# A change to a kernel

A Trainium2 kernel in Tile. Each change is traced through the code before it is run; then its result is given, and at the end why.

## The inputs

From the reference program:

~~~python
D_MODEL = 1024
BATCH = 1
SEQ = 1024
DEPTH = 1
D_MIX = D_MODEL
D_CONV = D_MIX // 2
D_RET = D_MIX - D_CONV
N_RET_HEADS = 4
RET_HEAD_DIM = D_RET // N_RET_HEADS
CONV_WIDTH = 31
CHUNK = 128
D_FF = ((8 * D_MODEL // 3 + 255) // 256) * 256
D_PLE = 256
ROPE_BASE = 10000.0
EPS = 1e-6
D_IN = 2 * D_CONV + 4 * D_RET
kernel_name = "hymba_conformer_retention_block"
_drawn_inputs = setup_inputs
def setup_inputs(seed: int = 0) -> dict:
    key = jax.random.key(seed)
    ks = jax.random.split(key, 20)
    f32 = jnp.float32
    def nrm(k, shape, scale):
        return jax.random.normal(k, shape, f32) * scale
    def gain(k, shape):
        return 1.0 + 0.01 * jax.random.normal(k, shape, f32)
    L = DEPTH
    return {
        "x": nrm(ks[0], (BATCH, SEQ, D_MODEL), 1.0),
        "p": nrm(ks[1], (DEPTH, BATCH, SEQ, D_PLE), 1.0),
        "mix_pre_norm": gain(ks[2], (L, D_MODEL)),
        "w_in": nrm(ks[3], (L, D_MODEL, D_IN), D_MODEL ** -0.5),
        "conv_dw_w": nrm(ks[4], (L, CONV_WIDTH, D_CONV), CONV_WIDTH ** -0.5),
        "conv_dw_b": nrm(ks[5], (L, D_CONV), 0.01),
        "conv_ln_w": gain(ks[6], (L, D_CONV)),
        "conv_ln_b": nrm(ks[7], (L, D_CONV), 0.01),
        "w_out": nrm(ks[8], (L, D_MIX, D_MODEL), D_MIX ** -0.5),
        "mix_post_norm": gain(ks[9], (L, D_MODEL)),
        "ffn_pre_norm": gain(ks[10], (L, D_MODEL)),
        "w_ffn_gate": nrm(ks[11], (L, D_MODEL, D_FF), D_MODEL ** -0.5),
        "w_ffn_up": nrm(ks[12], (L, D_MODEL, D_FF), D_MODEL ** -0.5),
        "w_ffn_down": nrm(ks[13], (L, D_FF, D_MODEL), D_FF ** -0.5),
        "ffn_post_norm": gain(ks[14], (L, D_MODEL)),
        "w_ple_gate": nrm(ks[15], (L, D_MODEL, D_MODEL), D_MODEL ** -0.5),
        "w_ple_proj": nrm(ks[16], (L, D_PLE, D_MODEL), D_PLE ** -0.5),
        "ple_post_norm": gain(ks[17], (L, D_MODEL)),
    }
def setup_inputs(seed=0):
    import zlib
    import numpy as np
    out = dict(_drawn_inputs(seed))
    spreads = {}
    factors = {'mix_pre_norm': 12.188,
     'conv_dw_b': 15.701,
     'conv_ln_w': 36.962,
     'conv_ln_b': 38.432,
     'mix_post_norm': 32.619,
     'ffn_pre_norm': 39.768,
     'ffn_post_norm': 175.449,
     'ple_post_norm': 200.0}
    for name, (base, spread) in spreads.items():
        noise = np.random.default_rng([zlib.crc32(name.encode()), seed]).standard_normal(out[name].shape)
        drawn = base * np.exp(spread * noise) if base else spread * noise
        out[name] = __import__('jax').numpy.asarray(drawn.astype(out[name].dtype))
    for name, factor in factors.items():
        out[name] = (out[name] * factor).astype(out[name].dtype)
    return out
~~~

## The kernel

This version passes the check below.

~~~python
import math
from contextlib import ExitStack
import concourse.bass as bass
import concourse.tile as tile
from concourse import mybir
from concourse._compat import with_exitstack
F32 = mybir.dt.float32
F32R = mybir.dt.float32r
AF = mybir.ActivationFunctionType
ALU = mybir.AluOpType
P = 128
S = 1024
D = 1024
NT = S // P
KC = D // P
HALF = 512
NC = 4
NH = 4
TAPS = 31
DFF = 2816
NM = DFF // P
NH_D = NM // 2
EPS = 1e-6
WARM = 15
GAMMA = [1.0 - 2.0 ** (-5.0 - h) for h in range(NH)]
V_CW = 0
V_CB = NC * TAPS
V_LW = V_CB + NC
V_LB = V_LW + NC
V_MW = V_LB + NC
V_N = V_MW + KC
C_ID = 0
C_TRI = P
C_GP = 2 * P
C_GK = C_GP + NH
C_GQ = C_GK + NH
C_GQ2 = C_GQ + NH
C_MH = C_GQ2 + NH
C_N = C_MH + NT
@with_exitstack
def block_kernel(ctx: ExitStack, tc: tile.TileContext, a, out):
    nc = tc.nc
    const = ctx.enter_context(tc.tile_pool(name="const", bufs=1))
    wp = ctx.enter_context(tc.tile_pool(name="wp", bufs=4))
    io = ctx.enter_context(tc.tile_pool(name="io", bufs=3))
    act = ctx.enter_context(tc.tile_pool(name="act", bufs=9))
    sm = ctx.enter_context(tc.tile_pool(name="sm", bufs=4))
    ps_b = ctx.enter_context(tc.tile_pool(name="ps_b", bufs=4, space=bass.MemoryType.PSUM))
    ps_m = ctx.enter_context(tc.tile_pool(name="ps_m", bufs=4, space=bass.MemoryType.PSUM))
    dram = ctx.enter_context(tc.tile_pool(name="dram", bufs=1, space=bass.MemoryType.DRAM))
    def bank(pool=None):
        pool = pool or ps_m
        nm = "bb" if pool is ps_b else "mb"
        return pool.tile([P, HALF], F32, name=nm, tag=nm)
    def tmp():
        return io.tile([P, HALF], F32, name="tmp", tag="tmp", bufs=3)
    def wb_half(name, c):
        w = io.tile([P, HALF], F32, name="wbh", tag="wbh", bufs=1)
        bcast_row(w, a[name][c * HALF:(c + 1) * HALF])
        return w
    def ring(name):
        return wp.tile([P, S], F32R, name=name, tag="w", bufs=9)
    def small(n=1, name="st", bufs=6):
        return sm.tile([P, n], F32, name=name, tag=f"{name}{n}", bufs=bufs)
    def slot(dt, name):
        return act.tile([P, 4 * S], dt, name=name, tag="act")
    def rows(t):
        return [t[:, i * S:(i + 1) * S] for i in range(4)]
    def halves(t):
        return t.rearrange("p (k x) -> p k x", k=KC)
    def f32(t):
        return t.bitcast(F32)
    cst = const.tile([P, C_N], F32, name="cst")
    vec = const.tile([P, V_N], F32, name="vec")
    junk = const.tile([P, HALF], F32, name="junk")
    ssa = const.tile([P, NT], F32, name="ssa")
    ident = cst[:, C_ID:C_ID + P]
    tri = cst[:, C_TRI:C_TRI + P]
    def split(dst_hi, dst_lo, src, pool_lo=False):
        nc.scalar.copy(out=dst_hi, in_=src)
        eng = nc.gpsimd if pool_lo else nc.vector
        eng.tensor_tensor(out=dst_lo, in0=src, in1=f32(dst_hi), op=ALU.subtract)
    def mm3(ps, sh, sl, mh, ml, first, last, again=False):
        nc.tensor.matmul(ps, lhsT=sh, rhs=mh, start=first, stop=False, skip_group_check=again)
        nc.tensor.matmul(ps, lhsT=sh, rhs=ml, start=False, stop=False, skip_group_check=again)
        nc.tensor.matmul(ps, lhsT=sl, rhs=mh, start=False, stop=last, skip_group_check=again)
    def load_split(src, dst_hi, dst_lo, pool_lo=False, raw=None):
        if raw is None:
            raw = wp.tile(list(src.shape), F32, name="raw", tag="raw", bufs=2)
        nc.sync.dma_start(out=raw, in_=src)
        split(dst_hi, dst_lo, raw, pool_lo)
    order = []
    A_BLOCK = {}
    def add_block(b):
        A_BLOCK[b] = len(order)
        order.append(a["w_in"][b])
    B_, K_, Q_, G_ = 4, 12, 8, 20
    for c in range(2):
        add_block(B_ + c)
        add_block(c)
        if c == 0:
            first_v = len(order)
            order += [a["w_v"][j] for j in range(4)]
    for h in range(NH):
        add_block(K_ + h)
        add_block(Q_ + h)
        if h < 2:
            add_block(B_ + h + 2)
            add_block(h + 2)
        elif h == 2:
            add_block(G_)
    for h in range(1, NH):
        add_block(G_ + h)
    n_pool = len(order)
    first_out = len(order)
    order += [a["w_out"][c, j] for c in range(2) for j in range(4)]
    NPAIR = NM // 2
    first_ple = len(order)
    order += [a["w_ple_gate"][c, j] for c in range(2) for j in range(4)]
    early = slot(F32R, "early")
    units = {}
    made = [0]
    def buffers(i):
        if i < 2:
            r = rows(early)
            return r[2 * i], r[2 * i + 1]
        return [ring("w" + n) for n in "hl"]
    def prepare(upto):
        while made[0] < min(upto, len(order)):
            i = made[0]
            src = order[i]
            with tc.high_priority(offset=400 if i > 5 else 0):
                hi, lo = [b.rearrange("p (k x) -> p k x", k=src.shape[1]) for b in buffers(i)]
                if i > 1:
                    load_split(src, hi, lo)
                else:
                    for k in (slice(0, 4), slice(4, KC)):
                        load_split(src[:, k, :], hi[:, k, :], lo[:, k, :])
            units[i] = hi, lo
            made[0] += 1
    def unit(i):
        prepare(min(i + 4, first_ple) if i < first_ple else i + 4)
        return units[i]
    def rsqrt_mean(ss, n, scale, bias=EPS):
        ms = small(n, "ms")
        nc.gpsimd.tensor_scalar(out=ms, in0=ss, scalar1=scale, scalar2=bias, op0=ALU.mult, op1=ALU.add)
        r = small(n, "rs")
        nc.gpsimd.tensor_tensor(out=r, in0=ms, in1=cst[:, C_MH:C_MH + n], op=ALU.pow)
        return r
    def sumsq(src, dst):
        ss = small(1, "ss")
        nc.scalar.activation(out=dst, in_=src, func=AF.Square, accum_out=ss)
        return ss
    def to_features(src, t, dst):
        c0 = (t % 4) * P
        for g in range(2):
            ps = bank()
            for j in range(4):
                k = 4 * g + j
                nc.tensor.transpose(ps[:, j * P:(j + 1) * P], src[:, k * P:(k + 1) * P], ident)
            split(dst[0][:, 4 * g:4 * g + 4, c0:c0 + P], dst[1][:, 4 * g:4 * g + 4, c0:c0 + P],
                  ps.rearrange("p (k x) -> p k x", k=4))
    def tile_mm(ps, parts, ws, t):
        cs = slice((t % 4) * P, (t % 4 + 1) * P)
        src_hi, src_lo = parts[t // 4]
        for j in range(4):
            hi, lo = ws[j]
            for i in range(2):
                k = 2 * j + i
                mm3(ps, src_hi[:, k, cs], src_lo[:, k, cs], hi[:, i, :], lo[:, i, :], k == 0, k == KC - 1)
    def block_mm(w, src):
        hi, lo = w
        ps = bank(ps_b)
        for k in range(KC):
            mm3(ps, hi[:, k, :], lo[:, k, :], src[0][:, k, :], src[1][:, k, :], k == 0, k == KC - 1)
        return ps
    HS = [slice(0, HALF), slice(HALF, S)]
    def bcast_row(dst, src):
        nc.sync.dma_start(out=dst, in_=src.partition_broadcast(P))
    pT = rows(slot(F32R, "pT"))
    pws = rows(slot(F32R, "pw"))
    pw = [r.rearrange("p (k x) -> p k x", k=2) for r in pws]
    R = [slot(F32R, "R0"), slot(F32R, "R1")]
    A = [slot(F32, f"A{i}") for i in range(3)]
    hs = [(halves(R[0]), halves(R[1]))]
    yc = slot(F32, "yc")
    v = halves(A[0])
    cosT, sinT, *u_rows = rows(A[1])
    kT_, qT_, kd_, sg_ = rows(A[2])
    r8 = const.tile([P, NT], F32, name="r8")
    ones = u_rows[1][:, 0:P]
    nc.gpsimd.memset(ones, 1.0)
    nc.scalar.copy(out=junk[:, 0:1], in_=ones[:, 0:1])
    warm = bank()
    for _ in range(WARM):
        nc.tensor.matmul(warm[:, 0:P], lhsT=ones, rhs=ones, start=True, stop=True)
    xr = rows(yc) + rows(A[0])
    sq = [kT_[:, h_] for h_ in HS]
    sums_ = qT_, sg_
    pe_d = dram.tile([NT, P, D], F32, name="pe_d")
    def pe_tiles(c, ts):
        for t in ts:
            ts_ = slice(t * P, (t + 1) * P)
            pe = bank(ps_b)
            for k in range(2):
                mm3(pe, pT[k][:, ts_], pT[2 + k][:, ts_], pw[c][:, k, :], pw[2 + c][:, k, :], k == 0, k == 1)
            o = tmp()
            nc.scalar.copy(out=o, in_=pe)
            nc.scalar.dma_start(out=pe_d[t][:, HS[c]], in_=o)
    def load_x(hf, ks=range(KC)):
        for k in ks:
            nc.sync.dma_start(out=xr[k][:, HS[hf]], in_=a["xT"][k][:, HS[hf]])
    def squares(hf):
        acc = sums_[0][:, HS[hf]]
        for k in range(KC):
            o = acc if k == 0 else sq[k % 2]
            nc.scalar.activation(out=o, in_=xr[k][:, HS[hf]], func=AF.Square)
            if k:
                nc.vector.tensor_tensor(out=acc, in0=acc, in1=o, op=ALU.add)
    def row_scales(hf):
        ss = bank()
        acc = sums_[0][:, HS[hf]]
        for t in range(4):
            nc.tensor.matmul(ss[:, t:t + 1], lhsT=acc[:, t * P:(t + 1) * P], rhs=ones[:, 0:1], start=True, stop=True)
        ms = small(4, "ms")
        nc.vector.tensor_scalar(out=ms, in0=ss[:, 0:4], scalar1=1.0 / D, scalar2=EPS, op0=ALU.mult, op1=ALU.add)
        r = r8[:, 4 * hf:4 * hf + 4]
        nc.gpsimd.tensor_tensor(out=r, in0=ms, in1=cst[:, C_MH:C_MH + 4], op=ALU.pow)
        diag = kd_[:, HS[hf]]
        for t in range(4):
            nc.vector.tensor_scalar(out=diag[:, t * P:(t + 1) * P], in0=ident, scalar1=r[:, t:t + 1], scalar2=None,
                                    op0=ALU.mult)
        yield
        ps = bank()
        nc.tensor.matmul(ps, lhsT=ones, rhs=diag, start=True, stop=True)
        yield ps
    def normed(hf, rb):
        for k in range(KC):
            x_ = xr[k][:, HS[hf]]
            nc.vector.scalar_tensor_tensor(out=x_, in0=x_, scalar=vec[:, V_MW + k:V_MW + k + 1], in1=rb,
                                           op0=ALU.mult, op1=ALU.mult)
            split(hs[hf][0][:, k, :], hs[hf][1][:, k, :], x_)
    load_split(a["p"][0], pT[0], pT[2])
    load_split(a["w_ple_proj"][0], pw[0], pw[2])
    load_split(a["p"][1], pT[1], pT[3], raw=sg_)
    nc.sync.dma_start(out=cst, in_=a["cst"])
    load_x(0)
    nc.sync.dma_start(out=vec, in_=a["vec"])
    raw = u_rows[0].rearrange("p (k x) -> p k x", k=2)
    nc.sync.dma_start(out=raw, in_=a["w_ple_proj"][1])
    load_x(1)
    pe_tiles(0, range(4))
    squares(0)
    split(pw[1], pw[3], raw)
    pe_tiles(0, range(4, 8))
    scales = row_scales(0)
    next(scales)
    prepare(2)
    pe_tiles(1, range(2))
    rb = next(scales)
    pe_tiles(1, range(2, 8))
    normed(0, rb)
    squares(1)
    prepare(6)
    nc.sync.dma_start(out=cosT, in_=a["cosT"])
    nc.sync.dma_start(out=sinT, in_=a["sinT"])
    R += [slot(F32R, "R2"), slot(F32R, "R3")]
    hs.append((halves(R[2]), halves(R[3])))
    yrow = rows(yc) + [None] * NH
    wv = [unit(first_v + j) for j in range(4)]
    def v_tile(t):
        ps = bank(ps_b)
        tile_mm(ps, hs, wv, t)
        nc.scalar.copy(out=v[:, t, :], in_=ps)
    taps = []
    chains = []
    def step(n=4):
        for _ in range(min(n, len(taps))):
            taps.pop(0)()
        for c in list(chains):
            if next(c, c) is c:
                chains.remove(c)
    def glu(c):
        u = u_rows[c % 2]
        wb_, wa = unit(A_BLOCK[B_ + c]), unit(A_BLOCK[c])
        for hf in range(2):
            if c == 0 and hf == 0:
                acc = [bank(ps_b) for _ in range(2)]
                for k in range(KC):
                    for n, w in enumerate((wb_, wa)):
                        mm3(acc[n], w[0][:, k, :], w[1][:, k, :], hs[0][0][:, k, :], hs[0][1][:, k, :], k == 0, k == KC - 1)
                scales = row_scales(1)
                next(scales)
                b_, a_ = acc
            else:
                b_ = block_mm(wb_, hs[hf])
                a_ = None
            nc.scalar.activation(out=sg_[:, HS[hf]], in_=b_, func=AF.Sigmoid)
            step()
            if a_ is None:
                a_ = block_mm(wa, hs[hf])
            nc.vector.tensor_tensor(out=u[:, HS[hf]], in0=a_, in1=sg_[:, HS[hf]], op=ALU.mult)
            if hf == 0:
                if c == 0:
                    v_tile(0)
                    normed(1, next(scales))
                    v_tile(1)
                step()
        def tap(s):
            j = V_CW + c * TAPS + 30 - s
            if s == 0:
                nc.vector.tensor_scalar(out=yrow[c], in0=u, scalar1=vec[:, j:j + 1],
                                        scalar2=vec[:, V_CB + c:V_CB + c + 1], op0=ALU.mult, op1=ALU.add)
            else:
                nc.vector.scalar_tensor_tensor(out=yrow[c][:, s:], in0=u[:, :S - s], scalar=vec[:, j:j + 1],
                                               in1=yrow[c][:, s:], op0=ALU.mult, op1=ALU.add)
        taps.extend((lambda s=s: tap(s)) for s in range(TAPS))
        step()
    def rotary(b, dst, then=None):
        w = unit(A_BLOCK[b])
        for hf in range(2):
            ps = block_mm(w, hs[hf])
            m1, m2 = tmp(), tmp()
            nc.vector.tensor_tensor(out=m1, in0=ps, in1=cosT[:, HS[hf]], op=ALU.mult)
            nc.vector.tensor_tensor(out=m2[0:64, :], in0=ps[64:128, :], in1=sinT[64:128, HS[hf]], op=ALU.mult)
            nc.vector.tensor_tensor(out=m2[64:128, :], in0=ps[0:64, :], in1=sinT[0:64, HS[hf]], op=ALU.mult)
            nc.vector.tensor_tensor(out=dst[:, HS[hf]], in0=m1, in1=m2, op=ALU.add)
            if hf == 1 and then is not None:
                chains.append(then)
            step(2)
    def retention(h, kT, qT):
        hd = slice(h * P, (h + 1) * P)
        kd = kd_.rearrange("p (c x) -> p c x", c=NT)
        for hf in range(2):
            pt = bank()
            for j in range(4):
                c = 4 * hf + j
                nc.tensor.transpose(pt[:, j * P:(j + 1) * P], kT[:, c * P:(c + 1) * P], ident)
            nc.scalar.activation(out=kd[:, 4 * hf:4 * hf + 4, :], in_=pt.rearrange("p (c x) -> p c x", c=4),
                                 func=AF.Copy, scale=cst[:, C_GK + h:C_GK + h + 1])
        yield
        state = None
        ons = []
        for hf in range(2):
            st_ps = bank()
            kv_ps = bank()
            for j in range(4):
                c = 4 * hf + j
                cs = slice(c * P, (c + 1) * P)
                js = slice(j * P, (j + 1) * P)
                nc.tensor.matmul(st_ps[:, js], lhsT=kT[:, cs], rhs=qT[:, cs], start=True, stop=True)
                if c < NT - 1:
                    nc.tensor.matmul(kv_ps[:, js], lhsT=kd[:, c, :], rhs=v[:, c, hd], start=True, stop=True)
            yield
            o_ps = bank()
            ss = small(4, "so")
            for j in range(4):
                c = 4 * hf + j
                cs = slice(c * P, (c + 1) * P)
                js = slice(j * P, (j + 1) * P)
                pT = sm.tile([P, P], F32, name="pT", tag="pT", bufs=2)
                nc.vector.scalar_tensor_tensor(out=pT, in0=st_ps[:, js], scalar=cst[:, C_GP + h:C_GP + h + 1],
                                               in1=tri, op0=ALU.mult, op1=ALU.mult)
                nc.tensor.matmul(o_ps[:, js], lhsT=pT, rhs=v[:, c, hd], start=True, stop=c == 0)
                if c > 0:
                    nc.tensor.matmul(o_ps[:, js], lhsT=qT[:, cs], rhs=state, start=False, stop=True)
                if c < NT - 1:
                    new = sm.tile([P, P], F32, name="state", tag="state", bufs=2)
                    if c == 0:
                        nc.vector.tensor_copy(out=new, in_=kv_ps[:, js])
                    else:
                        nc.vector.scalar_tensor_tensor(out=new, in0=state, scalar=float(GAMMA[h] ** P),
                                                       in1=kv_ps[:, js], op0=ALU.mult, op1=ALU.add)
                    state = new
                nc.scalar.activation(out=junk[:, js], in_=o_ps[:, js], func=AF.Square, accum_out=ss[:, j:j + 1])
            ms = small(4, "ms")
            nc.gpsimd.tensor_scalar(out=ms, in0=ss, scalar1=cst[:, C_GQ2 + h:C_GQ2 + h + 1], scalar2=EPS,
                                    op0=ALU.mult, op1=ALU.add)
            r = small(4, "rs")
            nc.gpsimd.tensor_tensor(out=r, in0=ms, in1=cst[:, C_MH:C_MH + 4], op=ALU.pow)
            r2 = small(4, "r2")
            nc.gpsimd.tensor_scalar(out=r2, in0=r, scalar1=cst[:, C_GQ + h:C_GQ + h + 1], scalar2=None, op0=ALU.mult)
            on = tmp()
            for j in range(4):
                js = slice(j * P, (j + 1) * P)
                nc.scalar.activation(out=on[:, js], in_=o_ps[:, js], func=AF.Copy, scale=r2[:, j:j + 1])
            ons.append(on)
            yield
        for hf in range(2):
            pt = bank()
            for j in range(4):
                js = slice(j * P, (j + 1) * P)
                nc.tensor.transpose(pt[:, js], ons[hf][:, js], ident)
            nc.scalar.copy(out=yrow[NC + h][:, HS[hf]], in_=pt)
            yield
    def conv_norm():
        nt = u_rows + [cosT, sinT]
        for t in range(NT):
            ps = bank()
            for c in range(NC):
                nc.tensor.transpose(ps[:, c * P:(c + 1) * P], yrow[c][:, t * P:(t + 1) * P], ident)
            bs = small(6, "bs")
            nc.vector.bn_stats(out=bs, in_=ps)
            mv = small(2, "mv")
            nc.vector.bn_aggr(out=mv, in_=bs)
            r = rsqrt_mean(mv[:, 1:2], 1, 1.0)
            nc.vector.tensor_scalar(out=nt[t // 2][:, HS[t % 2]], in0=ps, scalar1=mv[:, 0:1], scalar2=r,
                                    op0=ALU.subtract, op1=ALU.mult)
            if t in (1, 3, 5):
                yield
        for hf in range(2):
            for c in range(NC):
                ps = bank()
                for t in range(4 * hf, 4 * hf + 4):
                    o = (t % 2) * HALF + c * P
                    nc.tensor.transpose(ps[:, (t % 4) * P:(t % 4 + 1) * P], nt[t // 2][:, o:o + P], ident)
                nc.scalar.activation(out=yrow[c][:, HS[hf]], in_=ps, func=AF.Silu, scale=vec[:, V_LW + c:V_LW + c + 1],
                                     bias=vec[:, V_LB + c:V_LB + c + 1])
            yield
    def gate(h, hf, late=False):
        s_ = tmp()
        nc.scalar.activation(out=s_, in_=block_mm(unit(A_BLOCK[G_ + h]), hs[hf]), func=AF.Silu)
        step()
        yh = yrow[NC + h][:, HS[hf]]
        def mult():
            nc.vector.tensor_tensor(out=yh, in0=yh, in1=s_, op=ALU.mult)
        if late:
            return mult
        mult()
    def y_split(hf):
        hi, lo = hs[hf]
        for k in list(range(NC, KC)) + list(range(NC)):
            split(hi[:, k, :], lo[:, k, :], yrow[k][:, HS[hf]])
    glu(0)
    yh = slot(F32, "yh")
    yrow[NC:] = rows(yh)
    for t in range(2, NT):
        v_tile(t)
        step()
    glu(1)
    for h in range(NH):
        kT = kT_ if h < 3 else sg_
        rotary(K_ + h, kT)
        rotary(Q_ + h, qT_, retention(h, kT, qT_))
        if h < 2:
            glu(h + 2)
        elif h == 2:
            for hf in range(2):
                gate(0, hf)
    step(len(taps))
    chains.append(conv_norm())
    gate(1, 0)
    gate(2, 0)
    mult = gate(3, 0, late=True)
    gate(1, 1)
    gate(2, 1)
    mult()
    y_split(0)
    gate(3, 1)
    assert not chains and not taps
    y_split(1)
    x1_d = dram.tile([S, D], F32, name="x1_d")
    f_d = dram.tile([NM, P, S], F32, name="f_d")
    y0 = halves(A[0])
    x_rows = rows(A[1])
    *hn_rows, wb2 = rows(A[2])
    bcast_row(wb2, a["ffn_pre"])
    def half0(t, ps, dst, wb):
        nc.gpsimd.tensor_scalar(out=ssa[:, t:t + 1], in0=sumsq(ps, junk), scalar1=1.0 / D, scalar2=EPS,
                                op0=ALU.mult, op1=ALU.add)
        nc.vector.tensor_tensor(out=dst, in0=ps, in1=wb, op=ALU.mult)
    def half1(t, ps, y_, wb, x, out=None):
        ss = sumsq(ps, junk)
        d = tmp()
        nc.vector.tensor_tensor(out=d, in0=ps, in1=wb, op=ALU.mult)
        r = rsqrt_mean(ss, 1, 1.0 / D, ssa[:, t:t + 1])
        for c, s_ in enumerate((y_, d)):
            nc.vector.scalar_tensor_tensor(out=x[:, HS[c]], in0=s_, scalar=r, in1=x[:, HS[c]],
                                           op0=ALU.mult, op1=ALU.add)
            if out is not None:
                nc.sync.dma_start(out=out[:, HS[c]], in_=x[:, HS[c]])
    Q = [slice(i * HALF, (i + 1) * HALF) for i in range(4)]
    def chunks(t):
        return t.rearrange("p (k x) -> p k x", k=4)
    def load_group(g, raw):
        nc.sync.dma_start(out=raw, in_=(a["w_gate"], a["w_up"])[g % 2][g // 2])
        return raw
    def sums(raw):
        b11, b21, b22, b12 = (raw[:, q] for q in Q)
        be, ga = (wp.tile([P, S], F32, name=n, tag="raw", bufs=2) for n in ("tb", "tg"))
        t1, t2 = ga[:, Q[0]], be[:, Q[0]]
        for o, x, y in ((t1, b12, b11), (t2, b22, t1), (be[:, Q[1]], b22, b12), (ga[:, Q[1]], t2, b21)):
            nc.vector.tensor_tensor(out=o, in0=x, in1=y, op=ALU.subtract)
        return be, ga
    def halves_of(t, hi=None):
        hi, lo = ring("hi") if hi is None else hi, ring("lo")
        split(hi, lo, t)
        return hi, lo
    def delta(raw):
        de = ring("de")
        split(de[:, Q[0]], de[:, Q[1]], raw[:, Q[2]])
        return de
    def parts(al, be, ga, de):
        pair = lambda t, q: tuple(chunks(h_[:, Q[q]]) for h_ in t)
        return {"B11": pair(al, 0), "B21": pair(al, 1), "T2": pair(be, 0), "T3": pair(be, 1),
                "T1": pair(ga, 0), "T4": pair(ga, 1), "B22": (chunks(de[:, Q[0]]), chunks(de[:, Q[1]]))}
    def group(g):
        with tc.high_priority(offset=100 if g > 3 else 0):
            raw = load_group(g, work[0][:, (g % 2) * 4 * HALF:(g % 2 + 1) * 4 * HALF])
            be, ga = sums(raw)
            return parts(halves_of(raw[:, 0:S]), halves_of(be), halves_of(ga), delta(raw))
    wb = wb_half("mix_post", 0)
    w = [unit(first_out + j) for j in range(4)]
    for t in range(NT):
        ps = bank(ps_b)
        tile_mm(ps, hs, w, t)
        half0(t, ps, y0[:, t, :], wb)
    HR = [slot(F32, "HR0"), slot(F32, "HR1")]
    hr = [[chunks(h_[:, k * 4 * HALF:(k + 1) * 4 * HALF]) for k in range(2)] for h_ in HR]
    def to_raw(src, t):
        c0 = (t % 4) * P
        for k in range(2):
            ps = bank()
            for j in range(4):
                c = 4 * k + j
                nc.tensor.transpose(ps[:, j * P:(j + 1) * P], src[:, c * P:(c + 1) * P], ident)
            nc.scalar.copy(out=hr[t // 4][k][:, :, c0:c0 + P], in_=ps.rearrange("p (k x) -> p k x", k=4))
    comb = {}
    def room(n):
        s_ = slot(F32R, n)
        comb[n] = tuple(chunks(s_[:, i * 4 * HALF:(i + 1) * 4 * HALF]) for i in range(2))
        return comb[n]
    late = []
    wb = wb_half("mix_post", 1)
    w = [unit(first_out + 4 + j) for j in range(4)]
    for t in range(NT):
        ps = bank(ps_b)
        tile_mm(ps, hs, w, t)
        x1, hn = x_rows[t % 2], hn_rows[t % 3]
        nc.sync.dma_start(out=x1, in_=a["x"][t * P:(t + 1) * P, :])
        half1(t, ps, y0[:, t, :], wb, x1)
        nc.sync.dma_start(out=x1_d[t * P:(t + 1) * P, :], in_=x1)
        r = rsqrt_mean(sumsq(x1, hn), 1, 1.0 / D)
        nc.vector.scalar_tensor_tensor(out=hn, in0=x1, scalar=r, in1=wb2, op0=ALU.mult, op1=ALU.mult)
        late.append((hn, t))
        if t > 1:
            to_raw(*late.pop(0))
        if t == 2:
            raws = [load_group(0, A[1][:, 2 * S:4 * S])]
            alpha = halves_of(raws[0][:, 0:S], wp.tile([P, S], F32R, name="aux", tag="auxh", bufs=1))
            sums0 = sums(raws[0])
        if t == 5:
            for k, n in enumerate(("A11", "A12")):
                split(*room(n), hr[0][k])
            raws.append(load_group(1, A[0][:, 0:2 * S]))
    while late:
        to_raw(*late.pop(0))
    (a11, a12), (a21, a22) = hr
    for n in ("S2", "S3", "S1", "A22", "S4"):
        room(n)
    alpha1 = halves_of(raws[1][:, 0:S])
    KS = (slice(0, 2), slice(2, 4))
    def part(n, src, ks):
        split(comb[n][0][:, ks, :], comb[n][1][:, ks, :], src[:, ks, :])
    def both(o, x, y, op, ks, eng=nc.vector):
        eng.tensor_tensor(out=o[:, ks, :], in0=x[:, ks, :], in1=y[:, ks, :], op=op)
    beta0 = halves_of(sums0[0])
    for ks in KS:
        part("A22", a22, ks)
        both(a22, a21, a22, ALU.add, ks)
        both(a21, a11, a21, ALU.subtract, ks)
        both(a11, a22, a11, ALU.subtract, ks)
        part("S2", a11, ks)
    gamma0 = halves_of(sums0[1])
    sums1 = sums(raws[1])
    beta1 = halves_of(sums1[0])
    for ks in KS:
        part("S3", a21, ks)
    for ks in KS:
        part("S1", a22, ks)
    for ks in KS:
        both(a12, a12, a11, ALU.subtract, ks, nc.gpsimd)
    for ks in KS:
        part("S4", a12, ks)
    gamma1 = halves_of(sums1[1])
    ready = [parts(*g) for g in ((alpha, beta0, gamma0, delta(raws[0])), (alpha1, beta1, gamma1, delta(raws[1])))]
    fx = []
    turn = [0]
    def row():
        if turn[0] < 3:
            turn[0] += 1
            return tmp()
        if not fx:
            r_ = slot(F32, "fx")
            fx.extend(r_[:, i * HALF:(i + 1) * HALF] for i in range(8))
        turn[0] += 1
        return fx[(turn[0] - 4) % 8]
    def product(ps, w, x, first):
        (wh_, wl_), (xh, xl) = w, x
        for k in range(4):
            mm3(ps, wh_[:, k, :], wl_[:, k, :], xh[:, k, :], xl[:, k, :], first and k == 0, k == 3, again=not first)
    def strassen(w, x, sink, early=False):
        X = bank(ps_b)
        product(X, w["B11"], x["A11"], True)
        c1 = row()
        nc.scalar.copy(out=c1, in_=X)
        yield
        def second():
            product(X, w["B21"], x["A12"], False)
            sink(0, 0, X, None)
        if early:
            second()
            yield
        Y = bank(ps_b)
        product(Y, w["T2"], x["S2"], True)
        u2 = row()
        nc.vector.tensor_tensor(out=u2, in0=Y, in1=c1, op=ALU.add)
        yield
        if not early:
            second()
            yield
        product(Y, w["T3"], x["S3"], False)
        nc.vector.tensor_tensor(out=c1, in0=Y, in1=c1, op=ALU.add)
        yield
        Z = bank()
        product(Z, w["T1"], x["S1"], True)
        c22 = row()
        nc.vector.tensor_tensor(out=c22, in0=Z, in1=c1, op=ALU.add)
        sink(1, 1, c22, c22)
        yield
        W = bank()
        product(W, w["T4"], x["A22"], True)
        nc.vector.tensor_tensor(out=c1, in0=c1, in1=W, op=ALU.subtract)
        sink(1, 0, c1, c1)
        yield
        product(Z, w["B22"], x["S4"], False)
        nc.vector.tensor_tensor(out=u2, in0=u2, in1=Z, op=ALU.add)
        sink(0, 1, u2, u2)
        yield
    def gate_sink(s_):
        def sink(i, j, y, own):
            s_[i, j] = row() if own is None else own
            nc.scalar.activation(out=s_[i, j], in_=y, func=AF.Silu)
        return sink
    def up_sink(m, s_):
        def sink(i, j, y, own):
            o = s_[i, j] if own is None else own
            nc.vector.tensor_tensor(out=o, in0=y, in1=s_[i, j], op=ALU.mult)
            nc.sync.dma_start(out=f_d[2 * m + j][:, HS[i]], in_=o)
        return sink
    def run(*gens):
        gens = list(gens)
        while gens:
            gens = [g for g in gens if next(g, g) is not g]
    t_d = dram.tile([4, P, NH_D, HALF], F32, name="t_d")
    def down_sums(k):
        wd = a["w_down"]
        pin = tc.keep_in_program_order
        sub = lambda o, x, y: pin(nc.vector.tensor_tensor(out=o, in0=x, in1=y, op=ALU.subtract))
        b11, b12, b22 = tmp(), tmp(), tmp()
        for o, n in ((b11, 0), (b12, 3), (b22, 2)):
            pin(nc.sync.dma_start(out=o, in_=wd[n][:, k, :]))
        yield
        sub(b11, b12, b11)
        sub(b12, b22, b12)
        sub(b22, b22, b11)
        for o, n in ((b11, 0), (b12, 2), (b22, 1)):
            nc.sync.dma_start(out=t_d[n][:, k, :], in_=o)
        yield
        b21 = tmp()
        pin(nc.sync.dma_start(out=b21, in_=wd[1][:, k, :]))
        yield
        sub(b21, b22, b21)
        nc.sync.dma_start(out=t_d[3][:, k, :], in_=b21)
    NPAIR = NM // 2
    sums_d = (None for k in range(NH_D) for _ in down_sums(k))
    work = []
    for m in range(NPAIR):
        s_ = {}
        if m == 0:
            g0, g1 = ready.pop(0), ready.pop(0)
            pair = [strassen(g0, comb, gate_sink(s_), True), strassen(g1, comb, up_sink(m, s_), True)]
            for _ in range(4):
                for g in pair:
                    next(g)
            work.append(slot(F32, "work"))
            ready.append(group(2))
            run(*pair)
        else:
            for i in range(2):
                g0 = ready.pop(0)
                if 2 * m + i + 1 < 2 * NPAIR:
                    ready.append(group(2 * m + i + 1))
                n_ = 0
                for _ in strassen(g0, comb, (up_sink(m, s_) if i else gate_sink(s_))):
                    n_ += 1
                    if m > 1 and n_ in (2, 5):
                        next(sums_d, None)
    CH = [(k, min(k + 2, NH_D)) for k in range(0, NH_D, 2)]
    wr = slot(F32, "wr")
    fq = [slot(F32, f"fq{i}") for i in range(6)]
    def rows_of(q, k0, k1):
        r_ = 10 * q + k0 if k0 < 10 else 40 + q
        return fq[r_ // 8][:, (r_ % 8) * HALF:(r_ % 8 + k1 - k0) * HALF]
    Q11, Q22, Q21, Q12 = range(4)
    wbd = wp.tile([P, S], F32, name="wbd", tag="auxh", bufs=1)
    yb = [slot(F32, "yb0"), slot(F32, "yb1")]
    ybuf = [[y_[:, (4 * g + t) * HALF:(4 * g + t + 1) * HALF] for t in range(4)] for y_ in yb for g in range(2)]
    u3, c22, c11, u2 = ybuf
    def chunk_rows(t, n):
        return t.rearrange("p (k x) -> p k x", k=n)
    def load_f(q, i, kh, k0, k1):
        nc.sync.dma_start(out=chunk_rows(rows_of(q, k0, k1), k1 - k0),
                          in_=f_d[kh * NH_D + k0:kh * NH_D + k1, :, HS[i]].rearrange("k p x -> p k x"))
    def raw_w(n, k0, k1):
        return wr[:, (n % 4) * S:(n % 4) * S + (k1 - k0) * HALF]
    def load_w(n, src, k0, k1):
        nc.sync.dma_start(out=chunk_rows(raw_w(n, k0, k1), k1 - k0), in_=src[:, k0:k1, :])
    def pair_of(src, n):
        if n == 1:
            b = ring("s1")
            hi, lo = b[:, Q[0]], b[:, Q[1]]
        else:
            hi, lo = ring("sh"), ring("sl")
        split(hi, lo, src)
        return [t.rearrange("p (k x) -> p k x", k=n) for t in (hi, lo)]
    def vsum(o, x, y, op=ALU.add):
        nc.vector.tensor_tensor(out=o, in0=x, in1=y, op=op)
    def sums23(k0, k1):
        a11, s3, s2 = (rows_of(q, k0, k1) for q in (Q11, Q21, Q22))
        vsum(s3, a11, s3, ALU.subtract)
        vsum(s2, s2, s3, ALU.subtract)
    def sums14(k0, k1):
        s1, s4, s2 = (rows_of(q, k0, k1) for q in (Q11, Q12, Q22))
        vsum(s1, s1, s2)
        vsum(s4, s4, s2, ALU.subtract)
    wd = a["w_down"]
    SEVEN = [(Q11, wd[0], None, [(Q11, 0, 0)]), (Q12, wd[1], None, [(Q12, 0, 1), (Q21, 1, 0), (Q22, 1, 1)]),
             (Q22, t_d[1], sums23, []), (Q21, t_d[2], None, []), (Q11, t_d[0], sums14, [(Q21, 1, 1)]),
             (Q21, t_d[3], None, []), (Q12, wd[2], None, [])]
    steps = [(p, g) for p in range(7) for g in range(len(CH))]
    prepared = []
    done = [0, 0]
    def ahead(n):
        while len(prepared) < n and done[0] < len(steps):
            with tc.high_priority(offset=120):
                while done[1] < min(done[0] + 4, len(steps)):
                    p, g = steps[done[1]]
                    for f_ in SEVEN[p][3]:
                        load_f(*f_, *CH[g])
                    load_w(done[1], SEVEN[p][1], *CH[g])
                    done[1] += 1
                p, g = steps[done[0]]
                q, _, sums_, _ = SEVEN[p]
                if sums_ is not None:
                    sums_(*CH[g])
                n_ = CH[g][1] - CH[g][0]
                prepared.append((pair_of(rows_of(q, *CH[g]), n_), pair_of(raw_w(done[0], *CH[g]), n_)))
                done[0] += 1
    def mms(acc, t, ops, start, end, again):
        (sh, sl), (th, tl) = ops
        n = sh.shape[1]
        for i in range(n):
            cs = slice(t * P, (t + 1) * P)
            mm3(acc[t], sh[:, i, cs], sl[:, i, cs], th[:, i, :], tl[:, i, :], start and i == 0, end and i == n - 1, again)
    def product_d(acc, first, each=None, tail=0):
        n = len(CH)
        for g in range(n - tail):
            ahead(2)
            ops = prepared.pop(0)
            for t in range(4):
                mms(acc, t, ops, first and g == 0, g == n - 1, not first)
            if each is not None:
                each(g)
        if tail:
            ahead(tail)
            last = [prepared.pop(0) for _ in range(tail)]
            for t in range(4):
                for g, ops in enumerate(last):
                    mms(acc, t, ops, False, g == tail - 1, not first)
                yield t
    def run_d(*args, **kw):
        for _ in product_d(*args, **kw):
            pass
    def banks(pool):
        return [bank(pool) for _ in range(4)]
    def part0(t, y, dst, wb):
        half0(t, y, dst, wb)
    def part1(t, y, first_, wb, x, c):
        ss = sumsq(y, junk)
        d = tmp()
        nc.vector.tensor_tensor(out=d, in0=y, in1=wb, op=ALU.mult)
        r = rsqrt_mean(ss, 1, 1.0 / D, ssa[:, t:t + 1])
        for h_, s_ in ((1 - c, first_), (c, d)):
            nc.vector.scalar_tensor_tensor(out=x[:, HS[h_]], in0=s_, scalar=r, in1=x[:, HS[h_]],
                                           op0=ALU.mult, op1=ALU.add)
    ahead(2)
    bcast_row(wbd, a["ffn_post"])
    X = banks(ps_b)
    run_d(X, True)
    for t in range(4):
        nc.scalar.copy(out=u3[t], in_=X[t])
    Y = banks(ps_m)
    run_d(Y, True)
    for t in range(4):
        vsum(c11[t], Y[t], u3[t])
        half0(t, c11[t], c11[t], wbd[:, HS[0]])
    X = banks(ps_b)
    run_d(X, True)
    for t in range(4):
        vsum(u2[t], X[t], u3[t])
    Y = banks(ps_m)
    run_d(Y, True)
    for t in range(4):
        vsum(u3[t], Y[t], u2[t])
    Z = banks(ps_b)
    run_d(Z, True)
    for t in range(4):
        vsum(c22[t], Z[t], u3[t])
        half0(4 + t, c22[t], c22[t], wbd[:, HS[1]])
    x2 = rows(slot(F32, "x2a")) + rows(slot(F32, "x2b"))
    for t in (4, 5, 6, 7, 0, 1, 2, 3):
        nc.sync.dma_start(out=x2[t], in_=x1_d[t * P:(t + 1) * P, :])
    W = banks(ps_m)
    run_d(W, True)
    x2T = [None, (halves(slot(F32R, "x2T1h")), halves(slot(F32R, "x2T1l")))]
    for t in range(4):
        vsum(u3[t], u3[t], W[t], ALU.subtract)
        part1(4 + t, u3[t], c22[t], wbd[:, HS[0]], x2[4 + t], 0)
    def each(g):
        if 0 < g < 5:
            to_features(x2[3 + g], 3 + g, x2T[1])
    late = []
    for t in product_d(Z, False, each, 1):
        if t == 0:
            to_features(x2[7], 7, x2T[1])
            x2T[0] = halves(slot(F32R, "x2T0h")), halves(slot(F32R, "x2T0l"))
            pe_s = [slot(F32, "pe0"), slot(F32, "pe1")]
            pe = [r.rearrange("p (t x) -> p t x", t=4) for r in pe_s]
            for n in (1, 0):
                nc.sync.dma_start(out=pe[n], in_=pe_d[4 * n:4 * n + 4].rearrange("t p x -> p t x"))
        vsum(u2[t], Z[t], u2[t])
        part1(t, u2[t], c11[t], wbd[:, HS[1]], x2[t], 1)
        late.append((x2[t], t, x2T[0]))
    e0 = halves(slot(F32, "e0"))
    for c in range(2):
        wb = wb_half("ple_post", c)
        w = [unit(first_ple + 4 * c + j) for j in range(4)]
        for t in (4, 5, 6, 7, 0, 1, 2, 3):
            ps = bank(ps_b)
            tile_mm(ps, x2T, w, t)
            if late:
                to_features(*late.pop(0))
            sg = tmp()
            nc.scalar.activation(out=sg, in_=ps, func=AF.Sigmoid)
            nc.vector.tensor_tensor(out=sg, in0=pe[t // 4][:, t % 4, HS[c]], in1=sg, op=ALU.mult)
            if c == 0:
                half0(t, sg, e0[:, t, :], wb)
            else:
                half1(t, sg, e0[:, t, :], wb, x2[t], out[t * P:(t + 1) * P, :])
def _constants():
    import numpy as np
    half = 64
    ex = (-np.arange(half, dtype=np.float32) / np.float32(half)).astype(np.float64)
    fr = np.power(10000.0, ex).astype(np.float32)
    ang = (np.arange(S, dtype=np.float32)[:, None] * fr[None, :]).astype(np.float64).T
    cos, sin = np.cos(ang), np.sin(ang)
    cosT = np.concatenate([cos, cos], 0).astype(np.float32)
    sinT = np.concatenate([sin, -sin], 0).astype(np.float32)
    c = np.zeros((P, C_N), np.float64)
    c[:, C_ID:C_ID + P] = np.eye(P)
    j = np.arange(P)
    c[:, C_TRI:C_TRI + P] = (j[:, None] <= j[None, :])
    scale = P ** -0.5
    for h in range(NH):
        lg = math.log(GAMMA[h])
        c[:, C_GP + h] = scale * np.exp(-lg * (j + 1))
        c[:, C_GK + h] = scale * np.exp(lg * (P - 1 - j))
        c[:, C_GQ + h] = np.exp(lg * (j + 1))
        c[:, C_GQ2 + h] = np.exp(2 * lg * (j + 1)) / P
    c[:, C_MH:C_MH + NT] = -0.5
    return c.astype(np.float32), cosT, sinT
def _layout(i):
    import numpy as np
    g = {k: np.asarray(v) for k, v in i.items()}
    def cols(w, n):
        k, m = w.shape
        return np.ascontiguousarray(w.reshape(k // P, P, m // n, n).transpose(2, 1, 0, 3))
    def pairs(w, n=2):
        k = w.shape[0]
        return np.ascontiguousarray(w.reshape(k // 256, 2, P, n, HALF).transpose(3, 0, 2, 1, 4))
    def quarters(w):
        n = w.shape[1] // 256
        b = w.reshape(2, 4, P, n, 2, P).transpose(3, 0, 4, 2, 1, 5)
        return np.ascontiguousarray(np.stack([b[:, 0, 0], b[:, 1, 0], b[:, 1, 1], b[:, 0, 1]], 2).reshape(n, P, 4 * HALF))
    def rows4(w):
        b = w.reshape(2, NH_D, P, 2, HALF).transpose(0, 3, 2, 1, 4)
        return np.ascontiguousarray(np.stack([b[0, 0], b[1, 0], b[1, 1], b[0, 1]]))
    def chan(v):
        return v.reshape(NC, P).T
    cw = g["conv_dw_w"][0].T.reshape(NC, P, TAPS).transpose(1, 0, 2).reshape(P, NC * TAPS)
    vec = np.concatenate([cw, chan(g["conv_dw_b"][0]), chan(g["conv_ln_w"][0]), chan(g["conv_ln_b"][0]),
                          g["mix_pre_norm"][0].reshape(KC, P).T], 1)
    cst, cosT, sinT = _constants()
    return {
        "x": g["x"][0], "xT": g["x"][0].T.reshape(KC, P, S), "p": np.ascontiguousarray(g["p"][0, 0].T.reshape(2, P, S)), "w_in": cols(g["w_in"][0], P), "w_v": pairs(np.ascontiguousarray(g["w_in"][0][:, 2048:2560]), 1)[0],
        "vec": np.ascontiguousarray(vec),
        "w_out": pairs(g["w_out"][0]), "w_gate": quarters(g["w_ffn_gate"][0]), "w_up": quarters(g["w_ffn_up"][0]),
        "w_down": rows4(g["w_ffn_down"][0]), "w_ple_gate": pairs(g["w_ple_gate"][0]),
        "w_ple_proj": pairs(g["w_ple_proj"][0])[:, 0], "mix_post": g["mix_post_norm"][0],
        "ffn_pre": g["ffn_pre_norm"][0], "ffn_post": g["ffn_post_norm"][0], "ple_post": g["ple_post_norm"][0],
        "cst": cst, "cosT": cosT, "sinT": sinT,
    }
def kernel(**inputs):
    import numpy as np
    import concourse.bacc as bacc
    from concourse.bass_utils import run_bass_kernel_spmd
    nc = bacc.Bacc("TRN2", target_bir_lowering=False, num_devices=1)
    arrays, aps = {}, {}
    for name, v in _layout(inputs).items():
        v = np.ascontiguousarray(v)
        arrays[f"in_{name}"] = v
        aps[name] = nc.dram_tensor(f"in_{name}", v.shape, mybir.dt.from_np(v.dtype), kind="ExternalInput").ap()
    out = nc.dram_tensor("out_0", (S, D), F32, kind="ExternalOutput").ap()
    with tile.TileContext(nc) as tc:
        block_kernel(tc, aps, out)
    r = run_bass_kernel_spmd(nc, [arrays], core_ids=[0])
    return r.results[0]["out_0"].reshape(1, S, D)
~~~

## The check

Each version is built for the chip and then run in the instruction-level simulator with its race detector on. The run must end, and the outputs must be finite and agree with the reference within bounds. A version can fail by a data race, a semaphore race, a deadlock, NaN or inf, wrong values, a read of memory that it has not written, or a refusal by the build. The simulator fills memory that was never written with NaN and refuses most reads of bytes that still belong to an earlier tile. Tile gives a tile its slot at its first write; tiles of one tag take their slots in the order in which the code first writes them, while other ready work may be reordered; a deadlock over slots is found when the kernel is built.

## Change 1, to the kernel above

~~~diff
--- before.py
+++ after.py
@@ -463,7 +463,7 @@
     f_d = dram.tile([NM, P, S], F32, name="f_d")
     y0 = halves(A[0])
     x_rows = rows(A[1])
-    *hn_rows, wb2 = rows(A[2])
+    wb2 = wp.tile([P, S], F32, name="wb2", tag="auxh", bufs=1)
     bcast_row(wb2, a["ffn_pre"])
     def half0(t, ps, dst, wb):
         nc.gpsimd.tensor_scalar(out=ssa[:, t:t + 1], in0=sumsq(ps, junk), scalar1=1.0 / D, scalar2=EPS,
@@ -492,8 +492,9 @@
         for o, x, y in ((t1, b12, b11), (t2, b22, t1), (be[:, Q[1]], b22, b12), (ga[:, Q[1]], t2, b21)):
             nc.vector.tensor_tensor(out=o, in0=x, in1=y, op=ALU.subtract)
         return be, ga
-    def halves_of(t, hi=None):
-        hi, lo = ring("hi") if hi is None else hi, ring("lo")
+    def halves_of(t, hi=None, lo=None):
+        if hi is None:
+            hi, lo = ring("hi"), ring("lo")
         split(hi, lo, t)
         return hi, lo
     def delta(raw):
@@ -509,81 +510,76 @@
             raw = load_group(g, work[0][:, (g % 2) * 4 * HALF:(g % 2 + 1) * 4 * HALF])
             be, ga = sums(raw)
             return parts(halves_of(raw[:, 0:S]), halves_of(be), halves_of(ga), delta(raw))
+    al = rows(slot(F32R, "al"))
     wb = wb_half("mix_post", 0)
     w = [unit(first_out + j) for j in range(4)]
     for t in range(NT):
         ps = bank(ps_b)
         tile_mm(ps, hs, w, t)
         half0(t, ps, y0[:, t, :], wb)
-    HR = [slot(F32, "HR0"), slot(F32, "HR1")]
-    hr = [[chunks(h_[:, k * 4 * HALF:(k + 1) * 4 * HALF]) for k in range(2)] for h_ in HR]
-    def to_raw(src, t):
-        c0 = (t % 4) * P
-        for k in range(2):
-            ps = bank()
-            for j in range(4):
-                c = 4 * k + j
-                nc.tensor.transpose(ps[:, j * P:(j + 1) * P], src[:, c * P:(c + 1) * P], ident)
-            nc.scalar.copy(out=hr[t // 4][k][:, :, c0:c0 + P], in_=ps.rearrange("p (k x) -> p k x", k=4))
+        if t == 2:
+            raws = [load_group(0, A[1][:, 2 * S:4 * S])]
+            alpha0 = halves_of(raws[0][:, 0:S], al[0], al[1])
     comb = {}
     def room(n):
         s_ = slot(F32R, n)
         comb[n] = tuple(chunks(s_[:, i * 4 * HALF:(i + 1) * 4 * HALF]) for i in range(2))
-        return comb[n]
-    late = []
+    def place(n, src, i):
+        ps = bank()
+        for j in range(4):
+            nc.tensor.transpose(ps[:, j * P:(j + 1) * P], src[:, j * P:(j + 1) * P], ident)
+        cs = slice(i * P, (i + 1) * P)
+        split(comb[n][0][:, :, cs], comb[n][1][:, :, cs], ps.rearrange("p (k x) -> p k x", k=4))
+    H = [rows(slot(F32, "H0")), rows(slot(F32, "H1"))]
+    SRC = {n: {} for n in ("A11", "A12", "A22", "S1", "S2", "S3", "S4")}
+    def pair_sums(i):
+        (a11, a12), (a21, a22) = ([r[:, h_] for h_ in HS] for r in (H[0][i], H[1][i]))
+        s1 = y0[:, 4 + i, :]
+        for n, o, x, y, op in (("S1", s1, a21, a22, ALU.add), ("S3", a21, a11, a21, ALU.subtract),
+                               ("S2", a11, s1, a11, ALU.subtract), ("S4", a12, a12, a11, ALU.subtract)):
+            nc.vector.tensor_tensor(out=o, in0=x, in1=y, op=op)
+            SRC[n][i] = o
+        SRC["A22"][i] = a22
     wb = wb_half("mix_post", 1)
     w = [unit(first_out + 4 + j) for j in range(4)]
     for t in range(NT):
         ps = bank(ps_b)
         tile_mm(ps, hs, w, t)
-        x1, hn = x_rows[t % 2], hn_rows[t % 3]
+        x1, hn = x_rows[t % 2], H[t // 4][t % 4]
         nc.sync.dma_start(out=x1, in_=a["x"][t * P:(t + 1) * P, :])
         half1(t, ps, y0[:, t, :], wb, x1)
         nc.sync.dma_start(out=x1_d[t * P:(t + 1) * P, :], in_=x1)
         r = rsqrt_mean(sumsq(x1, hn), 1, 1.0 / D)
         nc.vector.scalar_tensor_tensor(out=hn, in0=x1, scalar=r, in1=wb2, op0=ALU.mult, op1=ALU.mult)
-        late.append((hn, t))
-        if t > 1:
-            to_raw(*late.pop(0))
         if t == 2:
-            raws = [load_group(0, A[1][:, 2 * S:4 * S])]
-            alpha = halves_of(raws[0][:, 0:S], wp.tile([P, S], F32R, name="aux", tag="auxh", bufs=1))
             sums0 = sums(raws[0])
+        if t == 4:
+            for n in ("A11", "A12"):
+                room(n)
+        if t >= 4:
+            for c, n in enumerate(("A11", "A12")):
+                place(n, H[0][t - 4][:, HS[c]], t - 4)
+            pair_sums(t - 4)
         if t == 5:
-            for k, n in enumerate(("A11", "A12")):
-                split(*room(n), hr[0][k])
             raws.append(load_group(1, A[0][:, 0:2 * S]))
-    while late:
-        to_raw(*late.pop(0))
-    (a11, a12), (a21, a22) = hr
-    for n in ("S2", "S3", "S1", "A22", "S4"):
+            alpha1 = halves_of(raws[1][:, 0:S], al[2], al[3])
+    def combine(n):
         room(n)
-    alpha1 = halves_of(raws[1][:, 0:S])
-    KS = (slice(0, 2), slice(2, 4))
-    def part(n, src, ks):
-        split(comb[n][0][:, ks, :], comb[n][1][:, ks, :], src[:, ks, :])
-    def both(o, x, y, op, ks, eng=nc.vector):
-        eng.tensor_tensor(out=o[:, ks, :], in0=x[:, ks, :], in1=y[:, ks, :], op=op)
+        for i in range(4):
+            place(n, SRC[n][i], i)
     beta0 = halves_of(sums0[0])
-    for ks in KS:
-        part("A22", a22, ks)
-        both(a22, a21, a22, ALU.add, ks)
-        both(a21, a11, a21, ALU.subtract, ks)
-        both(a11, a22, a11, ALU.subtract, ks)
-        part("S2", a11, ks)
+    combine("S2")
     gamma0 = halves_of(sums0[1])
     sums1 = sums(raws[1])
     beta1 = halves_of(sums1[0])
-    for ks in KS:
-        part("S3", a21, ks)
-    for ks in KS:
-        part("S1", a22, ks)
-    for ks in KS:
-        both(a12, a12, a11, ALU.subtract, ks, nc.gpsimd)
-    for ks in KS:
-        part("S4", a12, ks)
+    combine("S3")
+    delta0 = delta(raws[0])
     gamma1 = halves_of(sums1[1])
-    ready = [parts(*g) for g in ((alpha, beta0, gamma0, delta(raws[0])), (alpha1, beta1, gamma1, delta(raws[1])))]
+    combine("S1")
+    combine("A22")
+    delta1 = delta(raws[1])
+    combine("S4")
+    ready = [parts(alpha0, beta0, gamma0, delta0), parts(alpha1, beta1, gamma1, delta1)]
     fx = []
     turn = [0]
     def row():
~~~

### Trace

1. Hunks in order.
- `wb2` moves from row 3 of `A[2]` to a `wp` tile, tag `auxh`, bufs=1. `hn_rows` disappears.
- `halves_of` takes `hi` and `lo` together, else two ring tiles.
- A new act slot `al` (F32R, four rows) appears. `raws[0]` is loaded into `A[1][:, 2*S:4*S]` in the first w_out pass at t==2, and `alpha0` goes to `al[0], al[1]`.
- `HR`, `to_raw`, `part` and `both` go. `place` transposes one 512-wide row block and splits it from PSUM. `H0`/`H1` hold token-major `hn`. `pair_sums` forms S1 to S4 in token layout, S1 into `y0[:, 4 + i, :]`.
- `combine` makes the five remaining rooms, interleaved with beta, gamma and delta. `alpha1` goes to `al[2], al[3]`.

2. `wb2`: is it written before its first read, and does `auxh` have room? `bcast_row(wb2, a["ffn_pre"])` writes all [128, 1024]; the reads are `in1=wb2` at t=0..7. The old `aux` user of the tag is removed, and `wbd` is first written after wb2's last read. The tile is 4 KiB, as `aux` and `wbd` were, so no space changes. Closed.

3. `raws[0]` moves a pass earlier. Who else uses those bytes? Rows 2 and 3 of `A[1]` are `u_rows`, whose last readers are the taps and `conv_norm` (`nt = u_rows + [cosT, sinT]`), all earlier in the code, so the load is ordered after them by tracked dependencies. `x_rows` are rows 0 and 1, disjoint. `sums0` at second-pass t==2 and `delta0` still read intact data.

4. Act slots, nine of them. When the tail begins the holders are R0-R3, A0, A1, A2, yc, yh. New first writes: `al` (first pass, t==2), H0 (second pass, t=0), H1 (t=4), then A11, A12 (t=4).
- A2 is now free once retention ends, and yc and yh once `y_split` ends. That gives three slots for al, H0, H1.
- A11 and A12: hs[0] is (R0, R1), last read by `tile_mm` at t=3, since `parts[t // 4]` picks hs[1] from t=4. Both fit.
- S2 and S3 take R2 and R3 after the t=7 matmuls.

5. S1 is the next first write. Holders: A11, A12, S2, S3, A0, A1, al, H0, H1. A1 frees after the last `x1` reads, `sums0` and `delta0`. `delta0 = delta(raws[0])` precedes `combine("S1")`. Its ring tile is number 7 after beta0 (2), gamma0 (2), beta1 (2), out of nine; the w_out units free theirs by t=7. So S1 takes A1.

6. A22 is next. Holders are A11, A12, S2, S3, S1, A0, al, H0, H1. Does one free without A22?
- H1 needs A22's transposes and S3's; A22's transposes write only `mb` banks and can run without A22's slot, so H1's reads of a22 finish: `place` reads SBUF on PE, four `mb` banks for i=0..3. H1 may then free itself once S3 and `pair_sums` are done.
- `al` frees after the products with B11 and B21 of both g0 and g1. With `early=True` those are the first two stages: they need A11, A12, two `ps_b` banks and three `row()` results, and `turn[0] < 3` makes all three `tmp()`. No fx and no A22 is needed.
Thus A22 has a supply either way.

7. Is that reliance on later work circular on an engine queue? A22's four transposes can fill the four `mb` banks while S4's transposes wait. The X products use `ps_b`, so they remain ready and can be ordered first. If H1 serves A22 directly, even that is unnecessary: four banks hold all four blocks. No cycle.

8. S4, fx, work. S4 can take whichever of al and H1 is left. H0 frees after S4's transposes read the `a12` rows, since S2's source in the same tile was read earlier. fx, first written at the fourth `row()` (`u2` of g0, round three), can take H0. A0 frees after S1's blocks and `delta1`. delta1's ring tile is number 10 (beta0 2, gamma0 2, beta1 2, de0 1, gamma1 2, de1 1), so it waits for beta0, released by T2·S2 and T3·S3 in rounds three and four. Those need S2, S3 and fx, not A0. `work` then takes A0. Final holders: seven combinations, fx, work, which is nine. Closed.

9. `raw` tag, two slots: tb and tg of sums0 live until beta0 and gamma0; all w_out units are prepared before, because `unit` caps at `first_ple` and `unit(first_out + 4)`, called before the second pass, already prepares up to it. `sums1` follows gamma0. Closed.

10. Do `pair_sums` values match? Old: a22 ← a21+a22 (S1); a21 ← a11−a21 (S3); a11 ← S1−a11 (S2); a12 ← a12−S2 (S4). New: `("S1", s1, a21, a22, ADD)`, `("S3", a21, a11, a21, SUB)`, `("S2", a11, s1, a11, SUB)`, `("S4", a12, a12, a11, SUB)`; in this order S3 reads a11 before S2 overwrites it, and S4 reads the new a11. `a22` is never overwritten, so A22 is right. A11 and A12 are placed before `pair_sums` at each t; the later overwrite is a tracked write-after-read.

11. Indices. At t=4, i=0: H[0][0], H[1][0], with `hn` for t=4 just written to H[1][0]. At t=7, i=3: H[0][3], H[1][3]. `s1 = y0[:, 4 + i, :]` is y0's tile t itself, already read by `half1(t, ...)`. `raws[1]` covers columns 0..2047, that is y0 tiles 0..3, all consumed by t=5; s1 covers 2048..4095. No overlap.

12. `place`: `ps[:, j*P:(j+1)*P]` holds feature chunk j by 128 tokens, and it lands at `comb[n][0][:, j, i*P:...]`, a [128, 4, 128] view matching the rearranged bank. All four i fill 512 columns, so no unwritten byte is read by the products. The old layout was the same chunk and token order.

13. Engines: ScalarE copies PSUM to SBUF and VectorE subtracts with one PSUM input and one SBUF input. The Trainium skill's PSUM page allows VectorE at most one tensor input from PSUM, so this is legal. The GpSimd subtract was removed and the new sums are all SBUF on VectorE at partition 0.

14. Names: `room` no longer returns, and no caller uses a result. `alpha`, `hr`, `late` and `KS` have no remaining early uses; `late` is rebound before its later use. `halves_of` in `group` takes the default branch.

15. Nothing followed to a failure. The riskiest new access is A22's first write with all nine act slots held; it closes through `al`, released by the `early` products on `tmp()` rows, or through H1, whose reads go only to `mb` banks. The forecast is a pass, with the remaining doubt on slot deadlock.

Verdict before the run: it passes the check (chance of passing: 85 in 100).

### Result

The version passed the check. It also gave the right result on a Trainium2 chip.

## Why change 1 passed

A near version deadlocked:

~~~text
DeadlockException: Deadlock detected!
Tile wbd_6441 (needed by I-6470, InstDMACopy from kernel.py::179) is waiting for a slot of tag 'auxh' of pool 'wp' (bufs=1); all of that tag's slots are held by wb2_2730.
Tile wbh_8040 (needed by I-8041, InstDMACopy from kernel.py::179) is waiting for a slot of tag 'wbh' (without tag= or offset=, a tile's tag is its name) of pool 'io' (bufs=1); all of that tag's slots are held by wbh_3002.
Tile raw_3006 (needed by I-3007, InstDMACopy from kernel.py::90) is waiting for a slot of tag 'raw' (without tag= or offset=, a tile's tag is its name) of pool 'wp' (bufs=2); all of that tag's slots are held by tb_2849, tg_2850.
[cut]
~~~

From that version to this one:

~~~diff
--- before.py
+++ after.py
@@ -521,5 +521,4 @@
             raws = [load_group(0, A[1][:, 2 * S:4 * S])]
             alpha0 = halves_of(raws[0][:, 0:S], al[0], al[1])
-            sums0 = sums(raws[0])
     comb = {}
     def room(n):
@@ -553,4 +552,6 @@
         r = rsqrt_mean(sumsq(x1, hn), 1, 1.0 / D)
         nc.vector.scalar_tensor_tensor(out=hn, in0=x1, scalar=r, in1=wb2, op0=ALU.mult, op1=ALU.mult)
+        if t == 2:
+            sums0 = sums(raws[0])
         if t == 4:
             for n in ("A11", "A12"):
~~~

The change could most easily have broken in the two-slot `raw` tag. `tb` and `tg`, made by `sums0 = sums(raws[0])`, hold both slots until `beta0` and `gamma0` split them after the second w_out pass.

In the near version that call stood in the first pass. There `unit(first_out + 3)` had prepared only up to `first_out + 6`. Index `first_out + 7` is loaded by `unit(first_out + 4)`, after the first pass. Its staging tile needs a `raw` slot. Splitting `tb` needs `ring` tiles, which the code writes after that unit's own two, and those wait on the load. This closes the cycle.

The message says so: `raw_3006` waits while `tb_2849` and `tg_2850` hold the tag. That `raw_3006` is the staging tile of index `first_out + 7` is likely; it comes just after `wbh_3002`, likely `wb_half("mix_post", 1)`. The `wbd` and `wbh_8040` waits are likely downstream.

With the call under `if t == 2:` in the second pass, all w_out units are already staged, and `first_ple` caps further preparation. The kernel before the change had the same placement. The slot-order rule comes from the stated check; the slot holders come from the message.

The trace in hindsight. The forecast was right. Step 9 decided it: "all w_out units are prepared before, because `unit` caps at `first_ple`". It holds: `unit(first_out + 4)` brings preparation to `first_ple` before the loop containing `sums0`. The step is brief and leaves out the part that matters, that one unit was still unloaded during the first pass.

The recounts agree: nine act holders in steps 5 and 6, ring tiles 7 and 10, three `tmp()` rows before fx, and seven combinations plus fx and work.

Step 15 put the greatest risk on A22's slot; the near version's printed waits concern `auxh`, `wbh` and `raw`, though its message is cut. The pass settles the slot-deadlock doubt for this version. Step 7 relied on the scheduler reordering ready products.

To carry over. When a change moves a call that takes every slot of a small shared tag, find each later first write of that tag before the holders' release, including units a prefetch helper has not loaded yet. Check whether that release itself waits, through another tag's write order, on that later load.
